# A change to a kernel

A Trainium2 kernel in raw Bass. Each change is traced through the code before it is run; then its result is given, and at the end why.

## The inputs

From the reference program:

~~~python
D_MODEL = 2048
BATCH = 1
SEQ = 256
DEPTH = 2
N_MIXERS = 2
N_LAYERS_A = (DEPTH + 1) // 2
N_LAYERS_B = DEPTH // 2
DSA_PATTERNS = ((128, 1), (512, 4), (2048, 16))
DSA_GROUPS = len(DSA_PATTERNS)
DSA_HEADS = 16
DSA_HEAD_DIM = 128
DSA_WIDTH = DSA_HEADS * DSA_HEAD_DIM
DSA_BLOCK = 128
DSA_IN = 3 * DSA_GROUPS * DSA_WIDTH + DSA_WIDTH
MLA_HEADS = 16
MLA_Q_RANK = 512
MLA_KV_RANK = 512
MLA_NOPE = 128
MLA_ROPE = 64
MLA_V = 128
MLA_WIDTH = MLA_HEADS * MLA_V
MLA_IN = MLA_Q_RANK + MLA_KV_RANK + MLA_ROPE + MLA_WIDTH
MLA_QBLOCK = 128
ROPE_THETA = 10000.0
RMS_EPS = 1e-6
LN_EPS = 1e-5
DEEPNORM_ALPHA = (2 * DEPTH) ** 0.25
DEEPNORM_BETA = (8 * DEPTH) ** -0.25
D_MIX = D_MODEL
GLA_W = D_MIX // 4
GDN_W = D_MIX // 4
DIFF_W = D_MIX // 2
GLA_HEADS = 4
GLA_DV = GLA_W // GLA_HEADS
GLA_DK = GLA_DV // 2
GLA_RANK = 16
GLA_TAU = 16.0
GDN_HEADS = 4
GDN_D = GDN_W // GDN_HEADS
CONV_K = 4
DIFF_HEADS = 4
DIFF_DV = DIFF_W // DIFF_HEADS
DIFF_D = DIFF_DV // 2
CHUNK = 64
def setup_inputs(seed=0):
    out = dict(first_inputs(seed))
    for name, value in second_inputs(seed + 1).items():
        if name != "x":
            out[name + "_2"] = value
    return out
def setup_inputs(seed=0):
    import zlib
    import numpy as np
    out = dict(_drawn_inputs(seed))
    spreads = {}
    factors = {'mla_q_norm': 8.0,
     'mla_kv_norm': 8.0,
     'ln_g': 3.44,
     'norm_w_2': 3.26,
     'b_ada_2': 3.564,
     'gla_b_lr_2': 8.0,
     'gla_norm_w_2': 8.0,
     'gdn_norm_w_2': 6.493,
     'diff_q_norm_w_2': 8.0,
     'diff_k_norm_w_2': 8.0,
     'diff_norm_w_2': 7.683}
    for name, (base, spread) in spreads.items():
        noise = np.random.default_rng([zlib.crc32(name.encode()), seed]).standard_normal(out[name].shape)
        drawn = base * np.exp(spread * noise) if base else spread * noise
        out[name] = __import__('jax').numpy.asarray(drawn.astype(out[name].dtype))
    for name, factor in factors.items():
        out[name] = (out[name] * factor).astype(out[name].dtype)
    return out
~~~

## The kernel

This version passes the check below. Parts that the changes do not touch are left out, as marked.

~~~python
from contextlib import ExitStack
import concourse.bass as bass
import numpy as np
from concourse import mybir
F32 = mybir.dt.float32
F32R = mybir.dt.float32r
I32 = mybir.dt.int32
ALU = mybir.AluOpType
ACT = mybir.ActivationFunctionType
AX_X = mybir.AxisListType.X
P = 128
D = 2048
KT = D // P
T = 2
BW = 512
# ... lines 16 to 73 left out
def spare(c):
    for s, n0 in enumerate(SEAMS):
        if c - n0 in (-2, -1, 2, 3):
            return s, (c - n0) % 2
    return None
def lag(c):
    for n0 in SEAMS:
        if c - n0 in (-2, -1):
            return None
        if 0 <= c - n0 < 6:
            return 8 if n0 == EXACT else 4
    return 2
def chunk_at(c0, h):
    return c0 + (h - FIRST) // 2
def block_at(b):
    return (FIRST, NARROW)[b] if b < 2 else 8 * b
AT_DQ, AT_GATES, AT_DECAY, AT_CONV, AT_NATURAL = 14, 17, 17, 16, (21, 29, 37)
AT_GDN = (38, 62)
# ... lines 92 to 98 stand in the diff
K_ID, K_INV, K_MASK, K_TRI, K_TAIL, K_CH2, K_LEV, K_CHI, K_COL, K_LOW, K_UP, K_END = np.cumsum(
    [0, 128, 64 + 32 + 64 + 2, 4 * 384, 128, 128, 256, 6 * 128, 4, 256, 128, 128]).tolist()
def constants():
    i = np.arange(P)
    c = np.zeros((P, K_END), np.float32)
    c[:, K_ID:K_ID + 128] = np.eye(P)
    for g, (win, dil) in enumerate(((128, 1), (512, 4), (2048, 16), (256, 1))):
# ... lines 106 to 121 left out
    for k in range(6):
        pair = (i[:, None] >> (k + 1)) == (i[None, :] >> (k + 1))
        low = ((i[:, None] >> k) & 1 == 1) & ((i[None, :] >> k) & 1 == 0)
        c[:, K_LEV + k * 128:K_LEV + (k + 1) * 128] = pair & low
# ... lines 126 to 133 left out
class Side:
# ... lines 135 to 137 left out
    def upto(self, slot):
        while self.due is not None and self.due <= slot:
# ... lines 140 to 147 left out
    def sync(self):
        self.eng.wait_ge(self.sem, self.n)
def bcast(ap, n, axis):
    shape = list(ap.shape)
    shape.insert(axis, n)
    return ap.unsqueeze(axis).broadcast_to(shape)
def program(nc, io, out):
    with ExitStack() as ctx:
        def sb(name, cols, dt=F32):
            return ctx.enter_context(nc.sbuf_tensor(name, [P, cols], dt))
        def sem(name):
            return ctx.enter_context(nc.semaphore(name))
        CST = sb("constants", K_END)
        IDENT = CST[:, K_ID:K_ID + 128]
# ... lines 162 to 164 left out
        X = sb("x", T * D)[:, :].rearrange("p (t d) -> p t d", t=T)
        with nc.sbuf_tensor("y_weights", [P, T * D], F32R) as y_weights:
            YW = y_weights
# ... lines 168 to 180 left out
        with nc.sbuf_tensor("arena_weights", [P, ARENA], F32R) as arena_weights:
            ARW = arena_weights
        AR = sb("arena", ARENA)
        spot = [0]
        def take(cols, at=None):
# ... lines 186 to 196 left out
        TP = [ctx.enter_context(nc.psum_tensor(f"turn{a}", [P, BW], F32)) for a in range(2)]
        SP = ctx.enter_context(nc.psum_tensor("scores", [P, BW], F32))
        PV = ctx.enter_context(nc.psum_tensor("attended", [P, BW], F32))
# ... lines 200 to 216 left out
        exped = sem("exped")
        p_turned = sem("p_turned")
        pt_copied = sem("pt_copied")
        attended = sem("attended")
        att_read = sem("att_read")
# ... lines 222 to 226 left out
        dve_self, act_self, pool_self, pe_self = sem("dve_self"), sem("act_self"), sem("pool_self"), sem("pe_self")
# ... lines 228 to 240 left out
        def S(name):
            if name not in named:
                named[name] = sem(name)
            return named[name]
        block = ctx.enter_context(nc.Block())
        SM = take(2 * 384, 0).rearrange("p (r n) -> p r n", r=2)
        PR = take(2 * 384).rearrange("p (r n) -> p r n", r=2)
        PTS = take(2 * 384).rearrange("p (r n) -> p r n", r=2)
        STAT = take(512)
        TMP = take(1024)
        HEADS_END = spot[0]
        NM = STAT[:, 0:24].rearrange("p (g h t) -> p g h t", g=3, h=4)
# ... lines 253 to 255 left out
        LS = STAT[:, 48:64].rearrange("p (r h t) -> p r h t", r=2, h=4)
        RL = STAT[:, 64:72].rearrange("p (h t) -> p h t", h=4)
# ... lines 258 to 269 left out
        PROWS = PTS[:, 0, 0:128]
# ... lines 271 to 284 left out
        MPT = TMP[:, 512:1024].rearrange("p (r s) -> p r s", r=2)
# ... lines 286 to 296 left out
        LAM, NLAM, OML, EL = small[:, 504:505], small[:, 505:506], small[:, 506:507], small[:, 507:509]
        HTMP = TMP.rearrange("p (r n) -> p r n", r=2)
        DIAG = take(256, HEADS_END).rearrange("p (t n) -> p t n", t=T)
        def ada_col(l, third, k):
            at = 48 * l + 16 * third + k
            return ADC[:, at:at + 1]
# ... lines 303 to 314 left out
        UZ = [QST, KST]
        WT = quad(HEADS_END - 512)
        ST = [take(256, a).rearrange("p (h n) -> p h n", h=2) for a in (1536, 1792)]
        VNEW = [take(256, 2048).rearrange("p (h n) -> p h n", h=2), GB[:, 0:2, :]]
# ... lines 319 to 343 left out
        OG = take(1024, LAY + 1024).rearrange("p (a n) -> p a n", a=8)
        SQG = ATT
        CT0 = LAY + 12 * 259
        AQ, AK, AV = [[take(1024, at).rearrange("p (t n) -> p t n", t=T) for at in pair]
                      for pair in ((CT0, HEADS_END), (CT0 + 1024, HEADS_END + 1024), (CT0 + 2048, LATE))]
        DQT, DKT = [[x[p].rearrange("p t n -> p (t n)").rearrange("p (h s) -> p h s", h=4) for p in range(2)] for x in (AQ, AK)]
# ... lines 350 to 355 stand in the diff
            if s is None:
                return WH[:, c % 2], WL[:, c % 2]
            pair = [YW[:, a * D:(a + 1) * D] if s[1] else ARW[:, at:at + D] for a, at in enumerate(SPARE_AT[s[0]])]
            return [x.rearrange("p (k n) -> p k n", k=CK) for x in pair]
        @block.sync
        def _(sp):
            def load_x(g):
                cols = slice(g * BW, (g + 1) * BW)
                sp.dma_start(X[:, :, cols], io["x"][0].rearrange("(t p) d -> p t d", p=P)[:, :, cols]).then_inc(x_loaded[g], 16)
# ... lines 365 to 409 left out
            for n, (b, j) in enumerate(OUT_ORDER):
                load(C_DSA_OUT + n, io["dsa_w_out"][0], CK * j, b * BW)
            w = io["mla_w_in"][0]
            for b, (col, n) in enumerate(MLA_IN_COLS):
# ... lines 414 to 420 left out
            for n, (b, j) in enumerate(OUT_ORDER):
                load(C_MLA_OUT + n, io["mla_w_out"][0], CK * j, b * BW)
            for l in range(LAYERS):
                c = C_LAYERS + l * LAYER_CHUNKS
                for b, (col, n) in enumerate(IN_COLS):
# ... lines 426 to 429 left out
                for i, (b, j) in enumerate(OUT_ORDER):
                    load(chunk_at(c, IN_HALVES) + i, io["w_out_2"][l], CK * j, b * BW)
            y = out[0].rearrange("(t p) d -> p t d", p=P)
            for b in range(3):
                cols = slice(b * BW, (b + 1) * BW)
                sp.wait_ge(S("x_block"), X_BLOCKS * (LAYERS - 1) + b + 1)
                sp.dma_start(y[:, :, cols], X[:, :, cols]).then_inc(stored, 16)
# ... lines 437 to 441 left out
        def _(pe):
            mm = nc.tensor.matmul
            pe.sem_inc(half_used, 4)
            pe.sem_inc(p_turned, 2)
            pe.sem_inc(attended, 2)
# ... lines 447 to 558 left out
            def turn_in(g):
                pe.wait_ge(x_loaded[g], 16)
                for t in range(T):
                    pe.wait_ge(turn_lo, 2 * g + t + 1)
                    for q in range(4):
                        kt = 4 * g + q
                        ins = nc.tensor.transpose(TP[t][:, q * P:(q + 1) * P], X[:, t, kt * P:(kt + 1) * P], IDENT)
# ... lines 566 to 568 left out
            def scores(n, par, parts, v=None):
                pe.wait_ge(max_found, n + 1)
                for t in range(T):
                    o = SP[:, 0:128] if t == 0 else SP[:, 128:384]
                    for a, (q, kk) in enumerate(parts):
                        ins = mm(o, q[:, t * P:(t + 1) * P], kk[:, 0:(t + 1) * P], start=a == 0, stop=a == len(parts) - 1)
                ins.then_inc(scored, 1)
            def turn_p(n, par):
                pe.wait_ge(exped, 2 + n + 1)
                pe.wait_ge(pt_copied, n + 1)
                for q in range(3):
                    ins = nc.tensor.transpose(TP[0][:, q * P:(q + 1) * P], PR[:, par, q * P:(q + 1) * P], IDENT)
                ins.then_inc(p_turned, 1)
            def attend(n, par, vals):
                pe.wait_ge(pt_copied, 1 + n + 1)
                pe.wait_ge(att_read, n + 1)
                w = vals(0).shape[-1]
# ... lines 586 to 591 stand in the diff
                pe.wait_ge(max_found, seen + 1)
                for q in range(4):
                    at = 384 + 48 * l + 4 * b + q
                    ins = mm(SP[:, at:at + 1], ACC[:, e % 2, q * P:(q + 1) * P], ONES[:, 0:1], start=True, stop=True,
                             skip_group_check=True)
                ins.then_inc(ada_columned, 1)
            pe.wait_ge(ident_loaded, 16)
            turn_in(0)
            def windows():
# ... lines 601 to 606 left out
                for i in range(DSA_ITERS):
                    for g in range(GROUPS):
                        a, B = 3 * i + g, group_base(i, g)
                        for src, what, at, done in ((QN, 0, Q_TURN, q_turned), (KN, 2, K_TURN, k_turned)):
# ... lines 611 to 618 left out
                            for h in range(4):
                                for t in range(T):
                                    o = (h % 2) * 256 + t * P
                                    ins = nc.tensor.transpose(TP[h // 2][:, o:o + P], src[:, t, h * P:(h + 1) * P], IDENT)
                            ins.then_inc(done, 1)
                            summed(B + at, 4 * a)
                        for k in range(6):
# ... lines 626 to 630 left out
                            if 1 <= k <= 4:
                                turn_p(a * 4 + k - 1, (k - 1) % 2)
                            if k >= 2:
# ... lines 634 to 636 left out
                                attend(a * 4 + h, h % 2, lambda t: VN[:, t, h * P:(h + 1) * P])
# ... lines 638 to 640 left out
            def y_turns():
                last = group_base(DSA_ITERS - 1, 2)
                for g in range(4):
                    for t in range(T):
# ... lines 645 to 648 left out
                        for q in range(4):
                            kt = 4 * g + q
                            ins = nc.tensor.transpose(TP[t if g == 3 else 1][:, q * P:(q + 1) * P], Y[:, t, kt * P:(kt + 1) * P],
                                                      IDENT)
                        ins.then_inc(turned, 1)
            side, turns = Side(windows()), Side(y_turns())
            for h in range(DSA_HALVES):
# ... lines 656 to 660 left out
                if h == 8:
# ... lines 662 to 664 left out
                    nc.tensor.transpose(TP[0][:, 0:P], PROWS, IDENT).then_inc(rows_turned, 1)
# ... lines 666 to 824 left out
            def mixers(l):
# ... lines 826 to 838 left out
                for hp in range(2):
# ... lines 840 to 869 left out
                    for n in range(4):
# ... lines 871 to 876 left out
                        else:
# ... lines 878 to 882 left out
                            for h in range(2):
                                a = 2 * h + t
                                mm(PV[:, a * P:(a + 1) * P], QEZ[cc][:, a, :], old[:, h, :], start=False, stop=False,
# ... lines 886 to 892 left out
                        vals = [UZ[0][:, 2 * h, :] if n == 0 else VNEW[n % 2][:, h, :] for h in range(2)]
                        if n < 3:
                            for h in range(2):
                                ins = mm(SP[:, h * P:(h + 1) * P], KTL[:, 2 * h + t, :], vals[h], start=True, stop=True)
                            ins.then_inc(S("gdn_dstate"), 1)
                        for h in range(2):
                            a = 2 * h + t
                            ins = mm(PV[:, a * P:(a + 1) * P], QK[:, a, :], vals[h], start=n == 0 and h == 0, stop=n == 3,
                                     skip_group_check=True)
                        if hp == 1 and n < 2:
# ... lines 903 to 906 left out
                            tiles(TP[0], lambda o, a: nc.tensor.transpose(
                                o, (GQE, GKE)[n][:, (a % 2) * 256 + (a // 2) * P:(a % 2) * 256 + (a // 2) * P + P], IDENT),
# ... lines 909 to 921 left out
                for n in range(3):
# ... lines 923 to 926 left out
                    for q in range(2):
                        ins = mm((SP, PV, SP)[n][:, q * 256:(q + 1) * 256], KTZ[:, cc, t, q * P:(q + 1) * P],
# ... lines 929 to 944 left out
                for p in range(2):
                    d = 2 * (2 * l + p)
                    for q, x in enumerate((AQ, AK)):
                        yield (AT_DIFF[p], AT_TICKS[p] - 1)[q]
# ... lines 949 to 953 left out
                        else:
                            pe.wait_ge(S("diff_copied"), d + 1)
                        pe.wait_ge(S("diff_roped"), d + q + 1)
                        for h in range(4):
                            for t in range(T):
                                o = (h % 2) * 256 + t * P
# ... lines 960 to 986 stand in the diff
                    pe.wait_ge(S("y_ready"), 2 * l + 1 + g // 3)
                    for t in range(T):
                        pe.wait_ge(turn_lo, 44 + 16 * l + 2 * g + t + 1)
                        for q in range(4):
                            kt = 4 * g + q
                            ins = nc.tensor.transpose(TP[t][:, q * P:(q + 1) * P], Y[:, t, kt * P:(kt + 1) * P], IDENT)
                        ins.then_inc(turned, 1)
            def turn_h(l, i):
# ... lines 995 to 1002 left out
                else:
                    pe.wait_ge(S("h_made"), i + 1)
                    for q in range(4):
                        ins = nc.tensor.transpose(TP[i % 2][:, q * P:(q + 1) * P], HN[:, i % 4, q * P:(q + 1) * P], IDENT)
                ins.then_inc(turned, 1)
            for l in range(LAYERS):
# ... lines 1009 to 1016 left out
                def half(c, b, j, q):
                    par, w = (p0 + b) % 2, c % 2
# ... lines 1019 to 1022 left out
                    for k in (2 * q, 2 * q + 1):
                        kk = CK * j + k
                        first, last = kk == 0, kk == KT - 1
                        if 2 <= b <= 3:
                            for ct in range(4):
                                o = PJ[par][ct // 2][:, (ct % 2) * 256:(ct % 2) * 256 + 256]
                                f = slice(ct * P, (ct + 1) * P)
# ... lines 1030 to 1033 left out
                        else:
                            for t in range(T):
                                o = PJ[par][t][:, :]
                                tok = slice(t * P, (t + 1) * P)
# ... lines 1038 to 1045 left out
                for i, (b, j) in enumerate(OUT_ORDER[:14 if l + 1 == LAYERS else 12]):
# ... lines 1047 to 1056 left out
        def _(act):
            A = nc.scalar.activation
            own = Chain(act, act_self)
            for s, n in ((act_evacuated, 2), (exped, 2), (pt_copied, 1)):
                act.sem_inc(s, n)
            def round_half(c, q, n=BW):
                if c == 0 and q == 0:
# ... lines 1064 to 1071 stand in the diff
                A(hi[:, 2 * q:2 * q + 2, 0:n], RAW[:, c % 4, 2 * q:2 * q + 2, 0:n], ACT.Copy).then_inc(hi_made, 1)
            def round_narrow(c, n):
                act.wait_ge(raw_loaded[c % 4], 16 * (c // 4) + 16)
                act.wait_ge(half_used, 4 + 2 * (c - lag(c)) + 2)
                A(WH[:, c % 2].rearrange("p k n -> p (k n)")[:, 0:KT * n], RAW[:, c % 4].rearrange("p k n -> p (k n)")[:, 0:KT * n],
                  ACT.Copy).then_inc(hi_made, 2)
# ... lines 1078 to 1080 left out
                A(a, a, ACT.Sqrt).then_inc(rt_made, 1)
            def hi_part(i, base, src):
                t, g = PARTS[i]
                A(XTH[:, 4 * g:4 * g + 4, t * P:(t + 1) * P], src.rearrange("p (k s) -> p k s", k=4), ACT.Copy).then_inc(turn_hi, 1)
            def hi_in(g):
                for t in range(T):
# ... lines 1087 to 1095 stand in the diff
                A(PR[:, par, 128:384], SM[:, par, 128:384], ACT.Exp, bias=bias(1), accum_out=sums(1))\
                    .then_inc(exped, 1)
            def copy_pt(n, par):
                act.wait_ge(p_turned, 2 + n + 1)
                act.wait_ge(attended, n + 1)
                A(PTS[:, par, :], TP[0][:, 0:384], ACT.Copy).then_inc(pt_copied, 1)
            def block_done(c):
                act.wait_ge(half_used, 4 + 2 * c + 2)
            def evac(dst, par, t, **kw):
                return A(dst, PJ[par][t][:, 0:dst.shape[-1]], kw.pop("func", ACT.Copy), **kw)
            def windows():
                for i in range(DSA_ITERS):
                    for g in range(GROUPS):
                        a, B = 3 * i + g, group_base(i, g)
                        for dst, at, src, done in ((QT, Q_TURN, q_turned, qt_copied), (KTT, K_TURN, k_turned, kt_copied)):
                            yield B + at
                            act.wait_ge(src, 1 + a + 1)
                            own(A(dst[:, 0:2, :], TP[0][:, :].rearrange("p (h s) -> p h s", h=2), ACT.Copy))
                            A(dst[:, 2:4, :], TP[1][:, :].rearrange("p (h s) -> p h s", h=2), ACT.Copy).then_inc(done, 1)
                        for k in range(5):
                            yield B + TICKS + 2 * k
                            if k >= 1:
                                copy_pt(a * 4 + k - 1, (k - 1) % 2)
                            if k < 4:
                                al = (AL[:, k, :], DM[:, k, :]) if g else None
                                exps(a * 4 + k, k % 2, lambda t: NM[:, g, k, t:t + 1], lambda t: LS[:, min(g, 1), k, t:t + 1], al)
            def y_turns():
                last = group_base(DSA_ITERS - 1, 2)
                for g in range(4):
                    for t in range(T):
                        yield last + Y_TURNS[2 * g + t]
                        act.wait_ge(turned, 8 + 2 * g + t + 1)
                        A(XTH[:, 4 * g:4 * g + 4, t * P:(t + 1) * P],
                          TP[t if g == 3 else 1][:, :].rearrange("p (k s) -> p k s", k=4), ACT.Copy).then_inc(turn_hi, 1)
            def dsa_evac(b):
# ... lines 1131 to 1137 left out
                elif kind % 3 == 2:
                    block_done(4 * b + 3)
                    act.wait_ge(attended, 2 + 4 * (3 * i + kind // 3))
# ... lines 1141 to 1146 left out
            for h in range(DSA_HALVES + 32):
# ... lines 1148 to 1157 left out
                if h == 11:
                    act.wait_ge(rows_turned, 1)
                    A(ADC, TP[0][:, 0:P], ACT.Copy).then_inc(S("ada_rows"), 1)
# ... lines 1161 to 1198 left out
            def heads():
                for g, slot in enumerate(AT_RANKS):
# ... lines 1201 to 1203 left out
                    for t in range(T):
                        act.wait_ge(turned, 24 + 2 * g + t + 1)
                        A(CTH[:, 4 * g:4 * g + 4, t * P:(t + 1) * P], TP[t][:, :].rearrange("p (k s) -> p k s", k=4),
                          ACT.Copy).then_inc(turn_hi, 1)
                    if g == 0:
                        yield AT_KP[1]
                        act.wait_ge(kp_turned, 1)
                        A(KPT[:, :], TP[0][:, 0:256], ACT.Copy).then_inc(kp_copied, 1)
# ... lines 1212 to 1226 left out
            def mla_turns():
                for g in range(4):
                    for t in range(T):
                        yield (76, 77, 78, 79, 81, 82, 98, 98)[2 * g + t]
                        act.wait_ge(turned, 28 + 2 * g + t + 1)
                        A(XTH[:, 4 * g:4 * g + 4, t * P:(t + 1) * P],
                          TP[t if g == 3 else 1][:, :].rearrange("p (k s) -> p k s", k=4), ACT.Copy).then_inc(turn_hi, 1)
            def mla_evac(slot):
# ... lines 1235 to 1244 left out
                if 24 <= slot and at >= 8:
                    if q == 0:
                        act.wait_ge(q_turned, 1 + 12 + 2 * i)
                    else:
                        act.wait_ge(attended, 2 + 48 + 4 * i)
# ... lines 1250 to 1290 left out
            def diag(t):
                act.wait_ge(S("rms_made"), t + 1)
                A(DIAG[:, t, :], IDENT, ACT.Copy, scale=small[:, 34 + t:35 + t]).then_inc(S("diag_made"), 1)
            def affine(l, i):
# ... lines 1295 to 1300 left out
                for q in range(4):
                    cols = slice(q * P, (q + 1) * P)
# ... lines 1303 to 1308 left out
            def hi_exact(i):
                t, g = PARTS[i]
                ks, tok = slice(4 * g, 4 * g + 4), slice(t * P, (t + 1) * P)
                A(XTH[:, ks, tok], XE[:, ks, tok], ACT.Copy).then_inc(turn_hi, 1)
# ... lines 1313 to 1335 left out
            def gates(l):
# ... lines 1337 to 1348 left out
                A(GS[:, 16:24], GS[:, 16:24], ACT.Ln, bias=1.0).then_inc(S("gdn_exps"), 1)
# ... lines 1350 to 1356 left out
                A(GA[1], GA[1], ACT.Ln, bias=1.0).then_inc(S("gla_ln"), 1)
# ... lines 1358 to 1363 left out
                A(GS[:, 96:104], PV[:, 0:8], ACT.Exp).then_inc(S("gla_exps"), 1)
# ... lines 1365 to 1367 left out
            def mixers(l):
                def natural(u, j):
                    act.wait_ge(S("gdn_turned"), 3 * u + j + 1)
                    A((QS, KS, VB)[j], TP[0][:, :].rearrange("p (a n) -> p a n", a=4), ACT.Copy)\
# ... lines 1372 to 1383 left out
                for hp in range(2):
# ... lines 1385 to 1387 left out
                    own(A(QST, TP[0][:, :].rearrange("p (a n) -> p a n", a=4), ACT.Copy))
                    own(A(KST, TP[1][:, :].rearrange("p (a n) -> p a n", a=4), ACT.Copy))
# ... lines 1390 to 1394 left out
                    for k in range(1, 6):
# ... lines 1396 to 1399 left out
                        A(GTT, TP[0][:, :].rearrange("p (a n) -> p a n", a=4), ACT.Copy).then_inc(S("gdn_g_copied"), 1)
                    yield B + AT_UW
                    act.wait_ge(S("gdn_uw"), u + 1)
                    A(WT, TP[1][:, :].rearrange("p (a n) -> p a n", a=4), ACT.Copy).then_inc(S("gdn_w"), 1)
# ... lines 1404 to 1409 left out
                for q in range(2):
                    yield AT_GLA + 1 + 2 * q
                    act.wait_ge(S("gla_turned"), 2 * l + q + 1)
                    A((GQT, GKT)[q], TP[0][:, :].rearrange("p (a n) -> p a n", a=4), ACT.Copy).then_inc(S("gla_turned_copied"), 1)
# ... lines 1414 to 1419 left out
                for p in range(2):
                    for q in range(2):
                        if p == 1:
                            yield (AT_SPREAD + 3, AT_DIFF[1])[q]
                            root(DSUM)
                        yield (AT_DIFF[p], AT_TICKS[p] - 1)[q]
                        act.wait_ge(S("diff_turned"), 2 * (2 * l + p) + q + 1)
                        dst = (DQT, DKT)[q][p]
                        own(A(dst[:, 0:2, :], TP[0][:, :].rearrange("p (h s) -> p h s", h=2), ACT.Copy))
# ... lines 1429 to 1442 stand in the diff
                    if g == 2:
                        root(small[:, 16:32])
                    for t in range(T):
                        act.wait_ge(turned, 44 + 16 * l + 2 * g + t + 1)
                        A(XTH[:, 4 * g:4 * g + 4, t * P:(t + 1) * P], TP[t][:, :].rearrange("p (k s) -> p k s", k=4),
                          ACT.Copy).then_inc(turn_hi, 1)
            for l in range(LAYERS):
                c0 = C_LAYERS + l * LAYER_CHUNKS
                p0 = B_LAYERS % 2
                def evac_in(b):
                    block_done(c0 + (4 * b if b else 3))
                    par = (p0 + b) % 2
                    if b == 1:
                        own(A(LRT[0:32, :], PJ[par][0][0:32, 0:256], ACT.Copy))
# ... lines 1457 to 1467 left out
                    for t in range(T):
                        if b == 1:
                            continue
                        if b == 0:
                            own(evac(DQN[:, t, :], par, t))
                        elif b <= 3:
                            own(A(DT[:, 4 * (b - 1) + 2 * t:4 * (b - 1) + 2 * t + 2, 3:259],
                                  PJ[par][t][:, :].rearrange("p (j s) -> p j s", j=2), ACT.Copy))
                        elif b in (6, 7, 11, 15):
                            at = {6: 512, 7: 0, 11: 1024, 15: 1536}[b]
                            own(evac(Y[:, t, at:at + BW], par, t, func=ACT.Silu))
                        elif b <= 5:
                            own(evac((GQK, GV)[b - 4][:, t, :], par, t))
                        else:
                            own(evac((AQ, AK, AV)[b % 4][b // 12][:, t, :], par, t))
# ... lines 1483 to 1486 left out
                    elif b <= 3:
                        act.sem_inc(S("conv_src"), 1)
                    elif b in (6, 7, 11, 15):
                        act.sem_inc(S("gates_made"), 1)
                    elif b <= 5:
# ... lines 1492 to 1495 left out
                for h in range(AHEAD, HALVES):
                    if h == NARROW:
                        round_narrow(chunk_at(c0, h), IN_COLS[1][1])
                    elif h != NARROW + 1:
# ... lines 1500 to 1503 left out
                    elif slot < IN_HALVES and slot % 8 == 7:
# ... lines 1505 to 1539 left out
        def _(dve):
# ... lines 1541 to 1572 left out
            def maxima(n, par, scale, mask, neg, prev=None, dm=None, h=0):
                dve.wait_ge(scored, 1 + n + 1)
                dve.wait_ge(exped, n + 1)
# ... lines 1576 to 1639 left out
            def ada(slot):
                for a in ada_pieces(slot):
# ... lines 1642 to 1645 left out
                    for k in range(2):
                        for half in range(2):
                            cols = slice(256 * half, 256 * half + 256)
# ... lines 1649 to 1651 left out
                            else:
                                dve.wait_ge(dve_self, own.n - 1)
# ... lines 1654 to 1658 left out
            def windows():
                for i in range(DSA_ITERS):
                    for g in range(GROUPS):
                        a, B = 3 * i + g, group_base(i, g)
                        for k in range(6):
# ... lines 1664 to 1669 left out
                            if k >= 2:
                                h = k - 2
                                dve.wait_ge(attended, 2 + 4 * a + h + 1)
# ... lines 1673 to 1684 left out
                                dve.sem_inc(att_read, 1)
# ... lines 1686 to 1697 left out
            def y_turns():
                last = group_base(DSA_ITERS - 1, 2)
                for g in range(4):
                    for t in range(T):
                        yield last + Y_TURNS[2 * g + t]
                        dve.wait_ge(turn_hi, 8 + 2 * g + t + 1)
                        cols = slice(t * P, (t + 1) * P)
                        V.tensor_tensor(XTL[:, 4 * g:4 * g + 4, cols],
                                        TP[t if g == 3 else 1][:, :].rearrange("p (k s) -> p k s", k=4),
                                        XTH[:, 4 * g:4 * g + 4, cols].bitcast(F32), ALU.subtract).then_inc(turn_lo, 1)
# ... lines 1708 to 1739 left out
            def root_take(a, r):
                dve.wait_ge(rt_made, next(roots_made) + 1)
                own(V.reciprocal(r, a))
                own.sync()
# ... lines 1744 to 1761 left out
            def norm_part(t, g):
                cols = slice(g * BW, (g + 1) * BW)
# ... lines 1764 to 1843 left out
            def heads():
                for g, slot in enumerate(AT_RANKS):
# ... lines 1846 to 1849 left out
                    cols = slice(512 * g, 512 * g + 512)
# ... lines 1851 to 1878 left out
                for i in range(4):
# ... lines 1880 to 1899 left out
                    for k in range(6):
# ... lines 1901 to 1904 left out
                        if k >= 2:
                            h = k - 2
                            dve.wait_ge(attended, 2 + n + h + 1)
# ... lines 1908 to 1916 left out
                            dve.sem_inc(att_read, 1)
# ... lines 1918 to 1944 left out
            SUM, RT = small[:, 16:32], small[:, 32:48]
# ... lines 1946 to 2062 left out
            def mixers(l):
# ... lines 2064 to 2173 left out
                for hp in range(2):
# ... lines 2175 to 2276 left out
                    own(V.tensor_copy(OS2, quad_ps(PV)))
# ... lines 2278 to 2282 left out
                    else:
                        root_take(DSUM, DRT)
# ... lines 2285 to 2287 left out
                for n in range(2):
                    own(V.tensor_tensor(GQZ[n], GQT, bcast(COL[:, n, :], 4, 1), ALU.mult))
# ... lines 2290 to 2293 left out
                root_take(SUM, RT)
                scaled(OS2, OS2, RT[:, 0:4], DNW)
# ... lines 2296 to 2305 left out
                for n in range(3):
# ... lines 2307 to 2309 left out
                    for q2 in range(2):
                        for hf in range(2):
                            rows, cols = slice(64 * hf, 64 * hf + 64), slice(P * hf, P * hf + P)
                            o = SBD[rows, n, q2, cols]
                            ds = (SP, PV, SP)[n][rows, q2 * 256 + P * hf:q2 * 256 + P * hf + P]
                            if n == 0:
                                own(V.tensor_copy(o, ds))
                            else:
                                own(V.scalar_tensor_tensor(out=o, in0=SBD[rows, n - 1, q2, cols],
                                                           scalar=DEC[rows, q2, n:n + 1], in1=ds, op0=ALU.mult, op1=ALU.add))
# ... lines 2320 to 2323 left out
                    else:
                        dve.wait_ge(S("gla_att"), l + 1)
                        for q2 in range(2):
                            own(V.tensor_tensor(ATT[:, 4 * q2:4 * q2 + 4, :], quad_ps(TP[q2]), bcast(TRI, 4, 1), ALU.mult))
# ... lines 2328 to 2339 left out
                squares(OG, SUM[:, 0:8], SQG)
                own.sync()
                root_arg(128.0, RMS_EPS, SUM)
# ... lines 2343 to 2349 left out
                def gla_end(part):
                    if part == 0:
                        root_take(SUM, RT)
                        scaled(OG, OG, RT[:, 0:8], GNW)
                    else:
                        dve.wait_ge(S("gates_made"), 4 * l + 2)
                        for t in range(T):
                            y = Y[:, t, 0:512].rearrange("p (h n) -> p h n", h=4)
# ... lines 2358 to 2397 stand in the diff
                        own(V.tensor_tensor(y, y, UD.rearrange("p t h n -> p t (h n)"), ALU.mult))
                        own.sync()
                        dve.sem_inc(S("y_ready"), 1)
                    if p == 0:
                        for q in range(4):
                            yield AT_SPREAD + q
                            dve.wait_ge(gate_spread, 4 * l + q + 1)
                            own(V.tensor_copy(GT[:, q * BW:(q + 1) * BW], TP[q % 2][:, :]))
                            own.sync()
# ... lines 2407 to 2417 stand in the diff
                        yield AT_SPREAD + 4
                        root_take(DSUM, DRT)
                        for part in range(4):
                            yield AT_SPREAD + 4 + part
                            diff_scaled(1, AQ, 0, part)
                        for t in range(T):
# ... lines 2424 to 2428 left out
                        root_take(DSUM, DRT)
# ... lines 2430 to 2432 left out
                for g in range(4):
                    yield AT_TURNS[g]
                    if g == 2:
                        root_take(SUM, RT)
                        scaled(u4, u4, RT[:, 0:4], DFN, OML)
# ... lines 2438 to 2443 left out
                    if g == 0:
                        out_squares()
            for l in range(LAYERS):
                c0, b0 = C_LAYERS + l * LAYER_CHUNKS, B_LAYERS + l * LAYER_BLOCKS
                out0 = chunk_at(c0, IN_HALVES)
                def gated(t, b):
                    cols = slice(b * BW, (b + 1) * BW)
                    o = AR[:, 0:BW] if t else SQD[:, 0:BW]
                    own(V.tensor_tensor(o, PJ[(b0 + b) % 2][t][:, :], GT[:, cols], ALU.mult))
# ... lines 2453 to 2455 left out
                    own(V.tensor_tensor(X[:, t, cols], X[:, t, cols], o, ALU.add))
# ... lines 2457 to 2466 left out
                for h in range(AHEAD, HALVES):
# ... lines 2468 to 2472 left out
                    elif h != NARROW + 1:
# ... lines 2474 to 2584 left out
~~~

## The check

Each version is built for the chip and then run in the instruction-level simulator with its race detector on. The run must end, and the outputs must be finite and agree with the reference within bounds. A version can fail by a data race, a semaphore race, a deadlock, NaN or inf, wrong values, a read of memory that it has not written, or a refusal by the build. The simulator fills memory that was never written with NaN and refuses most reads of bytes that still belong to an earlier tile.

## Change 1, to the kernel above

~~~diff
--- before.py
+++ after.py
@@ -92,7 +92,7 @@
 AT_UW, AT_STEPS, AT_LEVELS = 15, 16, 4
 AT_GLA = 78
 AT_DIFF = (94, 114)
-AT_TICKS = (99, 121)
+AT_TICKS = (99, 120)
 AT_SPREAD = 105
 AT_TURNS = (126, 127, 128, 133)
 CLEAR_AT = 134
@@ -350,6 +350,7 @@
         UD = take(1024, LAY + 2048).rearrange("p (t h n) -> p t h n", t=T, h=2)
         GT = take(D, CT0)
         SQD = TMP
+        PD = TMP[:, 0:768].rearrange("p (r n) -> p r n", r=2)
         SPARE_AT = ((HEADS_END, HEADS_END + D), (LAY, LAY + D), (LAY, CT0 + D))
         def halves_of(c):
             s = spare(c)
@@ -586,6 +587,20 @@
                 mm(PV[:, 0:w], PTS[:, par, 0:128], vals(0), start=True, stop=True)
                 mm(PV[:, w:2 * w], PTS[:, par, 128:256], vals(0), start=True, stop=False)
                 mm(PV[:, w:2 * w], PTS[:, par, 256:384], vals(1), start=False, stop=True).then_inc(attended, 1)
+            def turn_pair(m, h):
+                pe.wait_ge(S("diff_joined"), m + 1)
+                if m > 0:
+                    pe.wait_ge(S("diff_prob_copied"), m)
+                for q in range(3):
+                    ins = nc.tensor.transpose(TP[0][:, q * P:(q + 1) * P], PD[:, h, q * P:(q + 1) * P], IDENT)
+                ins.then_inc(S("diff_prob_turned"), 1)
+            def attend_pair(m, h, vals):
+                pe.wait_ge(S("diff_prob_copied"), m + 1)
+                if m > 0:
+                    pe.wait_ge(S("diff_att_copied"), m)
+                mm(PV[:, 0:256], PTS[:, h, 0:128], vals(0), start=True, stop=True)
+                mm(PV[:, 256:512], PTS[:, h, 128:256], vals(0), start=True, stop=False)
+                mm(PV[:, 256:512], PTS[:, h, 256:384], vals(1), start=False, stop=True).then_inc(S("diff_attended"), 1)
             def columns(e, seen):
                 l, b = e // ADA_COLS, e % ADA_COLS
                 pe.wait_ge(ada_summed, e + 1)
@@ -960,27 +975,27 @@
                                 ins = nc.tensor.transpose(TP[h // 2][:, o:o + P], x[p][:, t, h * P:(h + 1) * P], IDENT)
                         ins.then_inc(S("diff_turned"), 1)
                     n0 = 64 + l * 8 + p * 4
-                    for k in range(6):
+                    for k in range(7):
                         yield AT_TICKS[p] + k
                         if k == 0:
                             pe.wait_ge(S("diff_copied"), d + 2)
                         if k < 4:
                             scores(n0 + k, k % 2, [(DQT[p][:, k, :], DKT[p][:, k, :])])
-                        if 1 <= k <= 4:
-                            turn_p(n0 + k - 1, (k - 1) % 2)
-                        if k >= 2:
-                            h = k - 2
-                            if k == 2:
+                        if k in (3, 5):
+                            turn_pair(d + k // 5, k // 5)
+                        if k in (4, 6):
+                            h = k // 6
+                            if h == 0:
                                 pe.wait_ge(S("diff_in"), 6 * l + 3 * p + 3)
-                            attend(n0 + h, h % 2, lambda t: AV[p][:, t, (h // 2) * 256:(h // 2 + 1) * 256])
+                            attend_pair(d + h, h, lambda t: AV[p][:, t, h * 256:(h + 1) * 256])
                     if p == 0:
                         for q in range(4):
                             yield AT_SPREAD + q
                             if q > 1:
                                 pe.wait_ge(gate_copied, 4 * l + q - 1)
                             for k in range(4):
-                                ins = mm(TP[q % 2][:, k * P:(k + 1) * P], bcast(ada_col(l, 2, 4 * q + k)[:, 0], P, 1), IDENT,
-                                         start=True, stop=True)
+                                ins = nc.tensor.transpose(TP[q % 2][:, k * P:(k + 1) * P],
+                                                          bcast(ada_col(l, 2, 4 * q + k)[:, 0], P, 1), IDENT)
                             ins.then_inc(gate_spread, 1)
                 for g in range(4):
                     yield AT_TURNS[g]
@@ -1064,8 +1079,10 @@
                     act.wait_ge(first_half_loaded, 16)
                 elif c == 0 or q == 0:
                     act.wait_ge(raw_loaded[c % 4], 16 * (c // 4) + 16)
-                if lag(c) is None:
-                    act.wait_ge(attended, 2 + (48, 64, 72)[spare(c)[0]])
+                if lag(c) is None and spare(c)[0] == 2:
+                    act.wait_ge(S("diff_attended"), 4)
+                elif lag(c) is None:
+                    act.wait_ge(attended, 2 + (48, 64)[spare(c)[0]])
                 else:
                     act.wait_ge(half_used, 4 + 2 * (c - lag(c)) + q + 1)
                 hi, _ = halves_of(c)
@@ -1087,9 +1104,12 @@
                     act.wait_ge(turned, 2 * g + t + 1)
                     A(XTH[:, 4 * g:4 * g + 4, t * P:(t + 1) * P], TP[t][:, :].rearrange("p (k s) -> p k s", k=4),
                       ACT.Copy).then_inc(turn_hi, 1)
-            def exps(n, par, bias, sums, alpha=None):
+            def exps(n, par, bias, sums, alpha=None, pair=None):
                 act.wait_ge(max_found, 1 + n + 1)
-                act.wait_ge(p_turned, n + 1)
+                if pair is None:
+                    act.wait_ge(p_turned, n + 1)
+                elif pair > 0:
+                    act.wait_ge(S("diff_joined"), pair)
                 if alpha is not None:
                     own(A(alpha[0], alpha[1], ACT.Exp))
                 own(A(PR[:, par, 0:128], SM[:, par, 0:128], ACT.Exp, bias=bias(0), accum_out=sums(0)))
@@ -1429,14 +1449,26 @@
                         A(dst[:, 2:4, :], TP[1][:, :].rearrange("p (h s) -> p h s", h=2), ACT.Copy)\
                             .then_inc(S("diff_copied"), 1)
                     n0 = 64 + l * 8 + p * 4
-                    for k in range(5):
+                    m0 = 2 * (2 * l + p)
+                    for k in range(7):
                         yield AT_TICKS[p] + k
+                        if k in (3, 5):
+                            h = k // 5
+                            act.wait_ge(S("diff_prob_turned"), m0 + h + 1)
+                            if m0 + h > 1:
+                                act.wait_ge(S("diff_attended"), m0 + h - 1)
+                            A(PTS[:, h, :], TP[0][:, 0:384], ACT.Copy).then_inc(S("diff_prob_copied"), 1)
                         if k < 4:
-                            exps(n0 + k, k % 2, lambda t: NM[:, 0, k, t:t + 1], lambda t: LS[:, 0, k, t:t + 1])
-                        if k >= 1:
-                            copy_pt(n0 + k - 1, (k - 1) % 2)
+                            exps(n0 + k, k % 2, lambda t: NM[:, 0, k, t:t + 1], lambda t: LS[:, 0, k, t:t + 1], pair=m0 + k // 2)
+                        if k in (4, 6):
+                            h = k // 6
+                            act.wait_ge(S("diff_attended"), m0 + h + 1)
+                            if 2 * l + p > 0:
+                                act.wait_ge(S("y_ready"), 2 * l + p)
+                            A(UD[:, :, h, :], PV[:, :].rearrange("p (t n) -> p t n", t=T), ACT.Copy)\
+                                .then_inc(S("diff_att_copied"), 1)
                     if p == 0:
-                        yield AT_SPREAD
+                        yield AT_SPREAD + 1
                         root(small[:, 16:32])
                 for g in range(4):
                     yield AT_TURNS[g]
@@ -2358,40 +2390,39 @@
                             own(V.tensor_tensor(y, y, OG[:, 4 * t:4 * t + 4, :], ALU.mult))
                         own.sync()
                         dve.sem_inc(S("gla_out_read"), 1)
-                def update(n0, h):
-                    dve.wait_ge(attended, 2 + n0 + h + 1)
-                    own(V.reciprocal(RL[:, h, :], LS[:, 0, h, :]))
-                    own.sync()
-                    if h % 2:
-                        own(V.tensor_scalar(RL[:, h, :], RL[:, h, :], NLAM, None, ALU.mult))
-                        own.sync()
-                    for t in range(T):
-                        ud = UD[:, t, h // 2, :]
-                        if h % 2 == 0:
-                            own(V.tensor_scalar(ud, PV[:, t * 256:(t + 1) * 256], RL[:, h, t:t + 1], None, ALU.mult))
-                        else:
-                            own(V.scalar_tensor_tensor(out=ud, in0=PV[:, t * 256:(t + 1) * 256],
-                                                       scalar=RL[:, h, t:t + 1], in1=ud, op0=ALU.mult, op1=ALU.add))
-                    own.sync()
-                    dve.sem_inc(att_read, 1)
+                def join(m, h):
+                    e, o = 2 * h, 2 * h + 1
+                    dve.wait_ge(exped, 2 + 64 + 2 * m + 2)
+                    own(V.reciprocal(RL[:, e:o + 1, :], LS[:, 0, e:o + 1, :]))
+                    own.sync()
+                    own(V.tensor_scalar(RL[:, o, :], RL[:, o, :], NLAM, None, ALU.mult))
+                    own.sync()
+                    if m > 1:
+                        dve.wait_ge(S("diff_prob_turned"), m - 1)
+                    for t, cols in enumerate((slice(0, 128), slice(128, 384))):
+                        own(V.tensor_scalar(PD[:, h, cols], PR[:, 1, cols], RL[:, o, t:t + 1], None, ALU.mult))
+                    for t, cols in enumerate((slice(0, 128), slice(128, 384))):
+                        dve.wait_ge(dve_self, own.n - 1)
+                        own(V.scalar_tensor_tensor(out=PD[:, h, cols], in0=PR[:, 0, cols], scalar=RL[:, e, t:t + 1],
+                                                   in1=PD[:, h, cols], op0=ALU.mult, op1=ALU.add))
+                    own.sync()
+                    dve.sem_inc(S("diff_joined"), 1)
                 u4 = UD.rearrange("p t h n -> p (t h) n")
                 for p in range(2):
                     n0 = 64 + l * 8 + p * 4
-                    for k in range(6):
+                    for k in range(5):
                         yield AT_TICKS[p] + k
+                        if k in (2, 4):
+                            join(2 * (2 * l + p) + k // 4, k // 4)
                         if k < 4:
                             maxima(n0 + k, k % 2, HD ** -0.5, 3, NM[:, 0, k, :], h=k)
-                        if k >= 2:
-                            update(n0, k - 2)
                         if p == 0 and k < 2:
                             gla_end(k)
                     def out_squares():
+                        dve.wait_ge(S("diff_att_copied"), 2 * (2 * l + p) + 2)
                         squares(u4, SUM[:, 0:4], SQD.rearrange("p (a n) -> p a n", a=4))
                         own.sync()
                         root_arg(256.0, RMS_EPS, SUM)
-                    if p == 0:
-                        yield AT_SPREAD - 1
-                        out_squares()
                     def out_end():
                         dve.wait_ge(S("gates_made"), 4 * l + 3 + p)
                         y = Y[:, :, 1024 + p * 512:1536 + p * 512]
@@ -2407,11 +2438,12 @@
                             dve.sem_inc(gate_copied, 1)
                             if q == 0:
                                 diff_squares(1, AQ, 0, 0)
+                                out_squares()
                             elif q == 1:
                                 diff_squares(1, AQ, 0, 1)
-                                root_take(SUM, RT)
                                 root_arg(128.0, RMS_EPS, DSUM)
                             elif q == 2:
+                                root_take(SUM, RT)
                                 scaled(u4, u4, RT[:, 0:4], DFN, OML)
                             else:
                                 out_end()
~~~

### Trace

1. Hunks in order.
 - `AT_TICKS[1]` moves from 121 to 120.
 - `PD` is a new name for `TMP[:, 0:768]`, beside `SQD = TMP`.
 - PE gains `turn_pair` (PD to `TP[0]`) and `attend_pair` (PTS and AV to `PV`). New semaphores: `diff_joined`, `diff_prob_turned`, `diff_prob_copied`, `diff_attended`, `diff_att_copied`.
 - The PE tick loop has 7 trips; the gate spread uses `transpose` instead of `mm`.
 - `round_half` waits on `diff_attended` 4 at seam 2.
 - `exps` takes `pair`. The ACT loop copies `TP[0]` to PTS and `PV` to UD; the root moves to slot 106.
 - DVE: `update` becomes `join`; `out_squares` moves to spread q=0 and `root_take(SUM, RT)` to q=2.

2. Arithmetic. The old form summed r0·(P0·V) and -λ·r1·(P1·V). `join` puts PR[1]·RL[o] into PD, RL[o] already multiplied by `NLAM`, then adds PR[0]·RL[e]. One product with V follows, which is equal by linearity. Columns 0:128 use t=0 and 128:384 use t=1, matching the three blocks in `attend_pair`. V slice `h * 256` equals the old `(h // 2) * 256`.

3. Indices. PE has d = 2(2l+p), ACT has m0 = 2(2l+p), and DVE passes 2(2l+p)+k//4. On PE, k=3,5 give h=0,1 through k//5 and k=4,6 give 0,1 through k//6. On DVE, k=2,4 give 0,1. The heads of pair m are 64+2m and 64+2m+1. With `exped` starting at 2, both are done at 2+64+2m+2, the value in `join`. For l=1, p=1, h=1, m=7 needs 82, which is 2 plus 80 heads.

4. Does the first group stall? ACT k=0,1 run heads 64 and 65 with pair=0 and no join wait. DVE k=2 joins at `exped` 68, then runs `maxima` for head 66. ACT k=2 waits `diff_joined` 1. PE k=3 issues `scores`, needing the maxima of head 66, then `turn_pair(0)`. ACT k=3 copies `TP[0]` before `exps` of head 67. PE k=4 needs `diff_prob_copied` 1; ACT k=4 needs `diff_attended` 1. DVE k=4 joins pair 1 at `exped` 70, PE k=5 turns it, ACT k=5 copies it, and PE k=6 attends. Each wait looks back to an earlier trip or an earlier operation of the same trip, so no cycle forms.

5. Does a later group overwrite PR? At p=1, m0=2, so `exps` waits `diff_joined` 2 before writing PR[0]. `join` increments after `own.sync()`, so its reads have finished. For m=0 the old turns were already seen by ACT through `copy_pt(63)`, which waited for `p_turned` 66.

6. PD reuse: m=2 waits `diff_prob_turned` 1 and m=3 waits 2, so each half has been transposed. Within a join the second pass reads PD after `dve.wait_ge(dve_self, own.n - 1)`: at t=0 that covers the first product, at t=1 the second. This matters because the Trainium skill's Vector page says DRAIN does not make a same-engine read-after-write safe.

7. Could `SQD` overwrite PD under PE? At slot 105 DVE first waits `gate_spread` 4l+1. PE issues that spread after `attend_pair(1)`, which waited for the copy of the turned PD. The final `out_squares`, in group g=0, waits `diff_att_copied` 4l+4. Both uses of TMP come after the transpose.

8. `TP[0]`: the first turn follows `diff_copied` d+2, and the next waits `diff_prob_copied` m. Spread q=0 follows the attend that waited for pair 1's copy. At p=1, the turns at 126 follow `attend_pair(3)` in PE order. ACT and PE never hold that bank together here.

9. `PV`: m=1 waits `diff_att_copied` 1, and m=4 waits 4. For m=0 DVE's earlier reads lie before the join that the turn needs. The next layer's PV uses follow `y_ready`, which follows `out_squares`. Any left-out `att_read` or `pt_copied` wait above the MLA counts is not printed; none printed asks for such a count.

10. PTS is rewritten at m=2 after `diff_attended` 1, and at m=3 after 2. For m=0,1 the MLA reads were seen by DVE through `attended` before the join that leads to ACT's copy.

11. UD now has ACT as writer and DVE as reader. `out_squares` waits for both copies. Before rewriting, ACT waits `y_ready` 2l+p: 1 at l=0, p=1; 2 at l=1, p=0. Two increments per layer match `2 * l + 1 + g // 3`. The closure reads p=0 at its call in the spread and p=1 at the final call.

12. Seam 2: `diff_attended` 4 is layer 0's four pairs, the old count 72. PE reaches it at slot 120+6=126, formerly 121+5=126. ACT's last copy is at 125 in both versions, so the earlier tick keeps the round's place. K is turned at 119 rather than 120, guarded by `diff_roped`. V of block 14 is needed at 124 and guarded by `diff_in`.

13. Spread: the old product gave out[i,j] = col[j], and transposing a broadcast column gives the same. Operands remain F32 in SBUF, with an F32 PSUM output.

14. Roots: SUM's argument is made at 105, ACT roots it at 106 and DVE takes it at 107. DSUM's argument is at 106, its root at 108 and its take at 109. Argument, root and take orders agree.

15. What left with the moved `root_take`? At q=1 it stood between `diff_squares(1, AQ, 0, 1)` and `root_arg(128.0, RMS_EPS, DSUM)`, and contained `own.sync()`. Now these calls are adjacent. Is DSUM read before its reduce lands? The printed `squares` calls are followed by an explicit `own.sync()` before `root_arg`, which shows that `squares` may not sync. The bodies of `diff_squares` and `root_arg` are left out, so this stays open: a race only if neither waits.

16. Weighing. Counts, banks and buffers close on printed lines. The riskiest new access is PD inside `SQD`, closed by `dve.wait_ge(gate_spread, 4 * l + q + 1)` and the `diff_att_copied` wait. The lost sync at q=1 is the one unclosed place and would show as a data race. A pass is the likelier forecast.

Verdict before the run: it passes the check (chance of passing: 64 in 100).

### Result

The version failed with a data race.

~~~text
RaceCondition: Single-core race (core 0)
READ(arena) without proper synchronization with prior op WRITE(arena) which is DVE instruction #2589, but this READ is only synchronized with DVE instructions through #2588.
Prior Instruction I-24514 : DVE TensorReduce wait:S[dve_self]>=1909 out=[dt.float32@arena_set+2380:[[14764, 128], [1, 4]]] in=[dt.float32@arena_set+14080:[[14764, 128], [128, 4], [1, 128]]] op=AluOpType.add axis=AxisListType.X  update:S[dve_self]++1
Current Instruction I-24515 : DVE TensorScalarPtr out=[dt.float32@arena_set+2376:[[14764, 128], [1, 16]]] in=[dt.float32@arena_set+2376:[[14764, 128], [1, 16]], 0.0078125, 0.000001] op0=AluOpType.mult reverse0=False op1=AluOpType.add reverse1=False apply_transpose=False is_tensor_scalar_addr=False is_scalar_tensor_tensor=False is_tensor_tensor_scan=False negate_second_output=False  update:S[dve_self]++1
~~~

## Trying a fix

Step 15 found this. DVE #2589, the TensorReduce of `diff_squares(1, AQ, 0, 1)`, writes four DSUM columns at arena 2380; the next TensorScalarPtr, from `root_arg(128.0, RMS_EPS, DSUM)`, reads sixteen from 2376, synchronized only through #2588. A completion wait must return between them.

~~~diff
--- before.py
+++ after.py
@@ -2442,4 +2442,5 @@
                             elif q == 1:
                                 diff_squares(1, AQ, 0, 1)
+                                own.sync()
                                 root_arg(128.0, RMS_EPS, DSUM)
                             elif q == 2:
~~~

`own.sync()` waits on `dve_self` for the count that includes the reduce, so `root_arg` reads all DSUM columns after they land. The wait counts only earlier DVE work, so it adds no cycle and moves no semaphore count. The remaining risk is a second fault that this race hid, such as scratch shared at q=0 or an order in the left-out root helpers; the printed argument, root and take orders agree. Chance of passing: 82 in 100.

The patched version passed the check.

The run confirms that the one `own.sync()` at q == 1 clears the race and that no second fault was hidden behind it under this check; the patched version was not run on a chip. It cures the fault: the reduce completes before `root_arg` reads. The moved `root_take` and the rest of the change stay, and only overlap between those two instructions is given up. The printed code shows no other place to mend.

## Why change 1 failed

Program order on VectorE does not order a read after a write; with no explicit drain between them, the reader needs a wait on the writer's completion. The Trainium skill's VectorE page gives this rule, having measured stale reads between consecutive DVE operations on trn2, so a chip could read old sums (not run). Before the change, the `own.sync()` inside `root_take(SUM, RT)` supplied the wait, and moving that call to q == 2 took it away.

The trace in hindsight. Step 15 reached the right place but left the matter open because the bodies of `diff_squares` and `root_arg` are not printed, and step 16 forecast a pass. That assumed one of the helpers waits for itself. The printed code points the other way: `squares(OG, SUM[:, 0:8], SQG)` and the `squares(u4, ...)` call in `out_squares` are both followed by `own.sync()` before `root_arg`, so there the caller supplies the wait. Step 6 had even stated the same-engine rule.

Step 12 is also inexact: ACT's last copy in the new loop, from `PV` to `UD`, is at k=6, slot 126; only the PTS copy is at 125. That does not bear on the failure.

To carry over. When a call is moved out from between two instructions on one engine, list the waits inside its body and check whether the instructions now adjacent write and read the same bytes. Where the other callers put a sync before the reader, treat its absence as a fault unless another wait for the writer's completion or an explicit drain stands before the read.
